# A change to a kernel

A Trainium2 kernel in raw Bass. Each change is traced through the code before it is run; then its result is given, and at the end why.

## The inputs

From the reference program:

~~~python
D_MODEL = 1024
BATCH = 1
SEQ = 256
DEPTH = 2
CHUNK = 64
Q_BLOCK = 128
N_MIXERS = 2
ATTN_HEADS = 8
ATTN_HEAD_DIM = D_MODEL // (2 * ATTN_HEADS)
ALIBI_MAX_BIAS = 8.0
MLSTM_INNER = 2 * D_MODEL
MLSTM_HEADS = 4
MLSTM_HEAD_DIM = MLSTM_INNER // MLSTM_HEADS
MLSTM_CONV = 4
QKV_BLOCK = 4
FFN_DENSE = ((8 * D_MODEL // 3 + 127) // 128) * 128
N_EXPERTS = 8
TOP_K = 2
FFN_EXPERT = 7 * D_MODEL // 2
N_ATTN_LAYERS = (DEPTH + 1) // 2
N_MLSTM_LAYERS = DEPTH // 2
NORM_EPS = 1e-6
kernel_name = 'hybrid_diffattn_mlstm_moe_trunk'
_drawn_inputs = setup_inputs
def setup_inputs(seed: int = 0) -> dict:
    key = jax.random.key(seed)
    ks = jax.random.split(key, 32)
    f32 = jnp.float32
    D, NA, NM = D_MODEL, N_ATTN_LAYERS, N_MLSTM_LAYERS
    DI, NH, DA = MLSTM_INNER, MLSTM_HEADS, ATTN_HEAD_DIM
    G = DI // QKV_BLOCK
    def nrm(k, shape, scale):
        return jax.random.normal(k, shape, f32) * scale
    b_gate = jnp.concatenate([nrm(ks[19], (NM, NH), 0.1),
                              jnp.linspace(3.0, 6.0, NH, dtype=f32)[None, :] + nrm(ks[20], (NM, NH), 0.1)], axis=-1)
    return {
        'x': nrm(ks[0], (BATCH, SEQ, D), 1.0),
        'c': nrm(ks[1], (BATCH, D), 1.0),
        'mod_w': nrm(ks[2], (DEPTH, D, 6 * D), D ** -0.5),
        'mod_b': nrm(ks[3], (DEPTH, 6 * D), 0.02),
        'norm_g': 1.0 + nrm(ks[4], (DEPTH, 4, D), 0.05),
        'attn_w_in': nrm(ks[5], (NA, D, 3 * D), D ** -0.5),
        'attn_w_out': nrm(ks[6], (NA, D, D), D ** -0.5),
        'attn_lambda': nrm(ks[7], (NA, 4, DA), 0.1),
        'attn_subln': 1.0 + nrm(ks[8], (NA, 2 * DA), 0.05),
        'ffn_w_gate': nrm(ks[9], (NA, D, FFN_DENSE), D ** -0.5),
        'ffn_w_up': nrm(ks[10], (NA, D, FFN_DENSE), D ** -0.5),
        'ffn_w_down': nrm(ks[11], (NA, FFN_DENSE, D), FFN_DENSE ** -0.5),
        'mlstm_w_in': nrm(ks[12], (NM, D, 2 * DI), D ** -0.5),
        'mlstm_conv_w': nrm(ks[13], (NM, MLSTM_CONV, DI), MLSTM_CONV ** -0.5),
        'mlstm_conv_b': nrm(ks[14], (NM, DI), 0.02),
        'mlstm_w_q': nrm(ks[15], (NM, G, QKV_BLOCK, QKV_BLOCK), QKV_BLOCK ** -0.5),
        'mlstm_w_k': nrm(ks[16], (NM, G, QKV_BLOCK, QKV_BLOCK), QKV_BLOCK ** -0.5),
        'mlstm_w_v': nrm(ks[17], (NM, G, QKV_BLOCK, QKV_BLOCK), QKV_BLOCK ** -0.5),
        'mlstm_w_gate': nrm(ks[18], (NM, 3 * DI, 2 * NH), (3 * DI) ** -0.5),
        'mlstm_b_gate': b_gate,
        'mlstm_skip': 1.0 + nrm(ks[21], (NM, DI), 0.05),
        'mlstm_norm': 1.0 + nrm(ks[22], (NM, DI), 0.05),
        'mlstm_w_out': nrm(ks[23], (NM, DI, D), DI ** -0.5),
        'moe_w_router': nrm(ks[24], (NM, D, N_EXPERTS), D ** -0.5),
        'moe_b_router': nrm(ks[25], (NM, N_EXPERTS), 0.01),
        'moe_w_gate': nrm(ks[26], (NM, N_EXPERTS, D, FFN_EXPERT), D ** -0.5),
        'moe_w_up': nrm(ks[27], (NM, N_EXPERTS, D, FFN_EXPERT), D ** -0.5),
        'moe_w_down': nrm(ks[28], (NM, N_EXPERTS, FFN_EXPERT, D), FFN_EXPERT ** -0.5),
    }
def setup_inputs(seed=0):
    import zlib
    import numpy as np
    out = dict(_drawn_inputs(seed))
    spreads = {}
    factors = {}
    for name, (base, spread) in spreads.items():
        noise = np.random.default_rng([zlib.crc32(name.encode()), seed]).standard_normal(out[name].shape)
        drawn = base * np.exp(spread * noise) if base else spread * noise
        out[name] = __import__('jax').numpy.asarray(drawn.astype(out[name].dtype))
    for name, factor in factors.items():
        out[name] = (out[name] * factor).astype(out[name].dtype)
    return out
~~~

## The kernel

This version passes the check below. Parts that the changes do not touch are left out, as marked.

~~~python
from collections import namedtuple
from contextlib import ExitStack
from functools import partial
import concourse.bass as bass
from concourse import mybir
ALU = mybir.AluOpType
ACT = mybir.ActivationFunctionType
F32 = mybir.dt.float32
I32 = mybir.dt.int32
U32 = mybir.dt.uint32
AX_X = mybir.AxisListType.X
P = 128
D = 1024
KT = D // P
S = 256
TT = S // P
# ... lines 17 to 21 left out
MH, MD = 4, 512
# ... lines 23 to 29 left out
EPS = 1e-6
# ... lines 31 to 37 left out
WC = 512
# ... lines 39 to 70 left out
FILLS = {}
# ... lines 72 to 80 left out
STAGES = {1: "ffn", 2: "x_m", 3: "moe"}
def fills_after_z(h):
    return FILLS["cell"] + (6 * h + 2 if h else 3)
EJ = FE // WC
# ... lines 85 to 89 left out
HALF = P // 2
THIRD = RANKS.index(3)
GROUPS = [[RANKS.index(r) for r in places] for places in ([1, 3, 5, 7], [2, 4, 6])]
WIDE_WIDTHS = list(range(P, S + 1, 16))
CHAIN_WIDTHS = [208, 176]
QUARTER = P // 4
SLIM_FROM = [2, 1]
SLIM_PLACES = [places[first] for places, first in zip(GROUPS, SLIM_FROM)]
# ... lines 98 to 102 left out
BASE = HALF * 3
Unit = namedtuple("Unit", "member round wide double first fill fills silu turn down downs")
Extra = namedtuple("Extra", "kind at half fill")
def chunk_parts(double):
    return [("gate", 0), ("gate", 1), ("up", 0), ("up", 1)] if double else [("gate", 0), ("up", 0)]
def down_parts(double):
    return [("down", 0), ("down", 1)] if double else [("down", 0)]
def chunk_place(part, half, first, double):
    n = DC if double else WC
    if part == "down":
        return None, None, first // WC + half
    return (slice(HK * half, HK * (half + 1)) if double else slice(0, KT)), slice(first, first + n), None
FIRST_PARTS = [(r, part, half) for r, (first, n) in enumerate(ROUNDS) for part, half in chunk_parts(n == DC)]
FIRST_PARTS += [(j, "down", 0) for j in range(EJ)]
FIRST_AT = {part: c for c, part in enumerate(FIRST_PARTS)}
def plan_groups():
    fill = silu = turn = down = 0
    plans, extras = [], []
    for g, places in enumerate(GROUPS):
        order = [(i, ORDER[g][:s].count(i)) for s, i in enumerate(ORDER[g])]
        assert sorted(order) == [(i, r) for i in range(len(places)) for r in range(len(ROUNDS) if i else EJ)] and order[-1][0]
        n = len(order)
        wide_end = order.index((0, EJ - 1)) + 1
# ... lines 126 to 132 stand in the diff
        units, more = [], {}
        for s in range(n + 1):
            if s < n:
                i, r = order[s]
                wide = i == 0
                double = not wide and r < LAST
                units.append(Unit(i, r, wide, double, r * (WC if wide else DC), fill, STEP if wide else 2 if double else 1, silu,
                                  turn, down, STEP if wide else 1))
                fill += units[-1].fills
                silu += STEP if wide else 1
                down += units[-1].downs
                turn += 0 if wide else 1
            more[s] = []
# ... lines 146 to 151 stand in the diff
UNITS, EXTRAS = plan_groups()
def extra_fills(g, kind):
    return [x.fill for s in sorted(EXTRAS[g]) for x in EXTRAS[g][s] if x.kind == kind]
def round_ahead(g, s):
    u = UNITS[g][s]
    return [i for i, v in enumerate(UNITS[g]) if v.member == u.member and v.round == u.round - 1][0]
def group_order(g):
    units = UNITS[g]
# ... lines 160 to 170 left out
GROUP_CHUNK = [{part: GROUP_BASE[g] + i for i, part in enumerate(group_order(g))} for g in range(2)]
# ... lines 172 to 175 left out
    for units in UNITS:
# ... lines 177 to 187 left out
def trunk(nc, a, out):
    with ExitStack() as ctx:
        def sb(name, shape, dt=F32):
            return ctx.enter_context(nc.sbuf_tensor(name, shape, dt))
        def sem(name):
            return ctx.enter_context(nc.semaphore(name))
# ... lines 194 to 197 left out
        gate_bc = flat_h[:, 0:D]
        scratch = flat_h[:, D:2 * D]
        ident = sb("ident", [P, P])
# ... lines 201 to 224 left out
        sq_sum = col(4 * TT)
        var = col(TT)
# ... lines 227 to 259 left out
        at = [0]
# ... lines 261 to 266 left out
        xn = area(2048, 0).rearrange("p (t d) -> p t d", t=TT)
        gated = xn
        halves = [slice(0, D // 2), slice(D // 2, D)]
# ... lines 270 to 308 left out
        y_sum = area(TT * D).rearrange("p (t d) -> p t d", t=TT)
# ... lines 310 to 330 left out
        yn = area(3 * WC).rearrange("p (i n) -> p i n", i=3)
        scat_w = selw
        scat_n = area(3 * S).rearrange("p (i s) -> p i s", i=3)
# ... lines 334 to 344 left out
        last_gated = [scratch, arena[:, 2048:2048 + D]]
# ... lines 346 to 348 left out
        ps = ctx.enter_context(nc.psum_tensor("ps", [P, 8, 512], F32))
# ... lines 350 to 385 left out
        sq_ready = sem("sq_ready")
        var_ready = sem("var_ready")
# ... lines 388 to 438 left out
        spread = sem("spread")
# ... lines 440 to 450 left out
        mulled = sem("mulled")
# ... lines 452 to 454 left out
        added = sem("added")
        group_spread = sem("group_spread")
# ... lines 457 to 467 left out
        any_scattered = sem("any_scattered")
        any_y = sem("any_y")
        any_copied = sem("any_copied")
        any_spread = sem("any_spread")
# ... lines 472 to 477 stand in the diff
            return xm[:, MK * h:MK * (h + 1), PAD:PAD + S]
        def head_weights(h):
            k = k_in[:, MK * h:MK * (h + 1), :].rearrange("p k s -> p (k s)")
            return k[:, 0:384], k[:, 384:768]
        def weights(matrix, first, n):
            if matrix.startswith("mod"):
                w = a["mod_w"][int(matrix[3])]
            else:
                w = {"attn_in": a["attn_w_in"], "attn_out": a["attn_w_out"], "gate": a["ffn_w_gate"],
                     "up": a["ffn_w_up"], "down": a["ffn_w_down"], "mlstm_in": a["mlstm_w_in"],
                     "mlstm_out": a["mlstm_w_out"]}[matrix][0]
            if matrix in ("attn_out", "down", "mlstm_out"):
                return w.rearrange("(k p) n -> p k n", p=P)[:, first:first + n, :]
            return w.rearrange("(k p) n -> p k n", p=P)[:, :, first:first + n]
        def down_rows(p):
            k = 2 * p
            i = [i for i, (m, f, n, r) in enumerate(PLAN) if m == "down" and f <= k < f + n][0]
            w = slot_down(i % SLOTS, PLAN[i][2])
            even, odd = w[:, k - PLAN[i][1]], w[:, k - PLAN[i][1] + 1]
            return i, even[:, 512:D], even[:, 0:512], odd[:, 512:D], odd[:, 0:512]
        SEVEN = {1: (FILLS["down"] + 1) % UB, 6: FILLS["down"] % UB, 2: (FILLS["down"] + 2) % UB, 5: 4, 3: 5, 7: 6, 4: 7}
# ... lines 499 to 505 left out
        def slot_down(s, k=DK):
            return ring[:, s, 0:k * D].rearrange("p (k n) -> p k n", n=D)
        order = {(m, f): i for i, (m, f, n, r) in enumerate(PLAN)}
# ... lines 509 to 540 left out
        def expert_chunk(sp, e, c):
# ... lines 542 to 549 left out
            if c in ASIDE:
                parts = aside[ASIDE.index(c)]
                n = HK // len(parts)
                for i, dst in enumerate(parts):
                    sp.dma_start(dst, src[:, i * n:(i + 1) * n]).then_inc(aside_landed[ASIDE.index(c)], 16)
# ... lines 555 to 591 left out
        def pool_program(pool):
# ... lines 593 to 632 left out
            def power(src, dst, width):
                pool.wait_ge(var_ready, powers.next())
# ... lines 635 to 643 left out
            for heads in (slice(0, TURNED), slice(TURNED, HEADS)):
                pool.wait_ge(var_ready, powers.next())
# ... lines 646 to 665 left out
            pool.tensor_copy(gate_bc, last_gate).then_inc(hx_ready, 2)
            for t in range(TT):
                tile_power(t)
        def act_program(act):
# ... lines 670 to 682 left out
            def normed_x(t):
                act.wait_ge(rstd_ready, t + 1)
                act.activation(xn[:, t], x[:, t], ACT.Copy, scale=rstd[:, t:t + 1]).then_inc(xn_ready, 1)
            def square(src, i):
                act.activation(squared[i % 4], src, ACT.Square, accum_out=sq_sum[:, i:i + 1]).then_inc(sq_ready, 1)
            def down_square(t, c):
                i = 2 * t + c
                act.activation(yw[:, t, halves[c]], squared[i], ACT.Square, accum_out=sq_sum[:, i:i + 1]).then_inc(sq_ready, 1)
            def modulate(n, t, k):
                b = ps[:, (FILLS[STAGES[n]] - 2 * TT + 2 * t) % UB]
                return act.activation(hT[:, k, t * P:(t + 1) * P], b[:, k * P:(k + 1) * P], ACT.Identity,
                                      scale=mul_c[:, n, k:k + 1], bias=modc[:, n // 2, 24 * (n % 2) + k:24 * (n % 2) + k + 1])
            def output_to_input(n, powers):
                done = 2 * TT * (n - 1)
                fills = FILLS[STAGES[n]] - 2 * TT
                for t in range(TT):
# ... lines 699 to 710 left out
                    if t:
                        act.wait_ge(u_full, fills + 1)
# ... lines 713 to 715 left out
                    act.activation(xn[:, t, halves[0]], x[:, t, halves[0]], ACT.Copy, scale=rstd[:, t:t + 1]).then_inc(xn_ready, 1)
# ... lines 717 to 719 left out
                act.wait_ge(u_full, fills + 3)
# ... lines 721 to 727 left out
            for t in range(TT):
                act.activation(xn[:, t], x[:, t], ACT.Square, accum_out=sq_sum[:, t:t + 1]).then_inc(sq_ready, 1)
# ... lines 730 to 812 left out
            act.nop().then_inc(silu_moe, 2)
            act.nop().then_inc(turn_free, 2)
            def expert(e, width):
# ... lines 816 to 853 left out
                        act.activation(eh[:, ft, 0:width], gate, ACT.Silu).then_inc(silu_moe, 1)
                act.wait_ge(freed, SLOTS + FIRST_RING)
                for st in range(tiles):
                    for n in range(tiles):
                        r = second_half(sw[st]) if n else slice(0, sw[st])
# ... lines 859 to 864 stand in the diff
                columns = lambda u: S if slim and u.member >= SLIM_FROM[g] else WC
                def hidden(u):
                    if u.wide:
                        for ft in range(STEP):
                            act.wait_ge(filled, u.fill + ft + 1)
                            if ft == 0 and u.round >= 2:
                                last = [v for v in units if v.wide][u.round - 2]
                                act.wait_ge(down_full, last.down + last.downs)
                            act.activation(ehw[u.round % 2][:, ft], ps[:, (u.fill + ft) % UB, 0:S], ACT.Silu).then_inc(silued, 1)
                    else:
# ... lines 875 to 877 left out
                        r = slice(0, P if u.double else HALF)
                        act.activation(hn[r, u.turn % 2, 0:columns(u)], ps[r, u.fill % UB, 0:columns(u)], ACT.Silu).then_inc(silued, 1)
                def turned_hidden(u):
                    act.wait_ge(turned, u.turn + 1)
                    earlier = [v for v in units if not v.wide and v.turn == u.turn - 2]
                    for v in earlier:
                        act.wait_ge(down_full, v.down + v.downs)
                    size = columns(u) if u.double else columns(u) // 2
                    act.activation(ehn[:, u.turn % 2, 0:size], ps[:, 6 + u.turn % 2, 0:size], ACT.Copy).then_inc(copied, 1)
                def scatters():
                    act.wait_ge(group_turned, g + 1)
                    act.activation(scat_w, ps[:, 4].rearrange("p (t s) -> p t s", t=TT), ACT.Copy)
                    narrow = len(GROUPS[g]) - 1
                    act.activation(scat_n[:, 0:2], ps[:, 5].rearrange("p (i s) -> p i s", i=2), ACT.Copy)\
                        .then_inc(group_scat, 1 if narrow > 2 else 2)
                    if narrow > 2:
                        act.activation(scat_n[:, 2], ps[:, 6, 0:S], ACT.Copy).then_inc(group_scat, 1)
                for s in range(n + 1):
                    if s < n and not units[s].wide:
                        hidden(units[s])
                    if s == 0:
                        scatters()
                    elif not units[s - 1].wide:
# ... lines 901 to 906 stand in the diff
                    v = ANY_UNIT[g] + s
                    for ft in range(2 * STEP if u.double else STEP):
                        act.wait_ge(any_full, ANY_FULL[v] + (ft // 2 * 2 + 2 if u.double else ft + 1))
                        if ft == 0 and s >= 2:
# ... lines 911 to 913 left out
                for i, cap in enumerate(CAPS[g]):
# ... lines 915 to 918 left out
                                   ACT.Copy).then_inc(any_scattered, 1)
                    act.wait_ge(any_y, m + 1)
                    for st in range(tiles):
                        for half in range(2):
# ... lines 923 to 928 stand in the diff
                by_slim = (SLIM_PLACES[g], [(QUARTER, partial(group, g, True)), (HALF, partial(group, g, False))])
# ... lines 930 to 938 stand in the diff
            return slice(P // 2, P // 2 + sw) if sw <= P // 2 else slice(0, sw)
        def gates_done(r, ft=None):
            if ft is None:
                return 2 + 2 * r + 1 if r < LAST else 2 + 2 * r + 2
# ... lines 943 to 958 left out
        def decide(eng, loaded, turns, inline, in_chain, chain_last):
            name = f"choice{choices.next()}"
            start = nc.cur_bb
            def compare(choice, path, prefix, found):
                place, options = choice
                later = []
                for w, chosen in options[:-1]:
                    here = nc.cur_bb
                    rest = f"{prefix}_over_{w}"
                    if isinstance(chosen, tuple):
                        later.append((f"{prefix}_{w}", f"{path}_{w}", here, chosen))
# ... lines 970 to 1011 left out
        def pe_program(pe):
# ... lines 1013 to 1054 left out
            def mod_turn(n):
                pe.wait_ge(mod_rows_ready, n)
                pe.transpose(ps[:, 6, 0:P], mod_rows, ident[:]).then_inc(mod_turned, 1)
            def transposes(src, ready, before):
                fills = [bank() for _ in range(KT // 2)]
# ... lines 1060 to 1067 left out
            def transposes_x(n):
                fills = [bank() for _ in range(2 * TT)]
# ... lines 1070 to 1092 left out
            def project(matrix, chunks, lhs, free, ahead=None):
                pe.wait_ge(t_free, free)
                last = chunks[-1][0] + chunks[-1][1] - 1
                for first, n in chunks:
# ... lines 1097 to 1100 left out
                    final = first + n - 1 == last
# ... lines 1102 to 1109 left out
                    else:
                        ins.then_inc(y_full if final else pe_read, 1)
# ... lines 1112 to 1212 left out
            def turn_heads(first, after, before):
                fills = [bank() for _ in range(first, after, 2)]
# ... lines 1215 to 1456 left out
            def expert(e, width):
# ... lines 1458 to 1473 left out
                def free_owed(ins):
                    if owed[0]:
                        ins.then_inc(freed, owed[0])
                        owed[0] = 0
# ... lines 1478 to 1575 left out
                def down(j):
# ... lines 1577 to 1630 left out
                ins.then_inc(spread, 1)
# ... lines 1632 to 1634 left out
            pe.nop().then_inc(step_full, 2)
            pe.nop().then_inc(turn_full, 2)
            def group(g, w, slim):
# ... lines 1638 to 1640 left out
                narrow = len(GROUPS[g]) - 1
# ... lines 1642 to 1649 left out
                def free_owed(ins):
                    if owed[0]:
                        ins.then_inc(freed, owed[0])
                        owed[0] = 0
# ... lines 1654 to 1670 left out
                def gathered(s, k):
                    if s == 0 and g == 0:
                        pe.wait_ge(group_x, max(k, units[0].fill % UB + UB) + 1)
                    elif s == k == 0:
                        pe.wait_ge(mulled, extra_fills(0, "near")[-1] + 1)
                def wide_step(s, part):
# ... lines 1677 to 1679 left out
                    for ft in range(STEP):
                        if half == 0 and u.fill + ft >= UB:
                            pe.wait_ge(mulled, u.fill + ft - UB + 1)
# ... lines 1683 to 1692 left out
                def double_step(s, part):
# ... lines 1694 to 1696 left out
                    if fill >= UB:
                        pe.wait_ge(mulled, fill - UB + 1)
# ... lines 1699 to 1713 left out
                def single_step(s):
# ... lines 1715 to 1717 left out
                    if u.fill >= UB:
                        pe.wait_ge(mulled, u.fill - UB + 1)
# ... lines 1720 to 1735 left out
                def turn(s):
                    u = units[s]
                    pe.wait_ge(mulled, u.fill + u.fills)
                    if u.turn >= 2:
                        pe.wait_ge(copied, u.turn - 1)
                    if s and units[s - 1].wide:
                        pe.wait_ge(added, units[s - 1].down + units[s - 1].downs)
# ... lines 1743 to 1750 left out
                def wide_down(s):
                    u = units[s]
                    wd = arrived(s, "down")
                    if u.down:
                        pe.wait_ge(added, u.down)
                    pe.wait_ge(mulled, u.fill + u.fills)
# ... lines 1757 to 1768 left out
                def narrow_down(s):
# ... lines 1770 to 1775 left out
                    if u.down:
                        pe.wait_ge(added, u.down)
# ... lines 1778 to 1791 left out
                def extra(x):
                    b = ps[:, x.fill % UB]
                    pe.wait_ge(mulled, x.fill - UB + 1)
                    if x.kind == "turn":
                        last = [v for v in units if v.wide][-1]
                        pe.wait_ge(added, last.down + last.downs)
# ... lines 1798 to 1802 left out
                    elif x.kind == "spread":
                        pe.wait_ge(mulled, extra_fills(g, "turn")[-1] + 1)
# ... lines 1805 to 1816 left out
                    else:
                        for j in range(2):
                            k = 2 * x.at + j
                            for t in range(TT):
                                ins = pe.matmul(b[:, j * S:j * S + 2 * HALF], xn[:, t, k * P:(k + 1) * P], sel_g[:, t, 0:2 * HALF],
                                                start=(t == 0), stop=(t == TT - 1))
                                if j == t == 0:
                                    free_owed(ins)
                    ins.then_inc(filled, 1)
                def spread_narrow():
                    pe.wait_ge(added, units[-1].down + units[-1].downs)
                    first_slim = SLIM_FROM[g] - 1 if slim else narrow
                    for t in range(TT):
                        for i in range(first_slim):
                            for half in range(2):
                                r = slice(half * HALF, (half + 1) * HALF)
                                ins = pe.matmul(ps[:, 4 + 2 * t + half], scat_n[r, i, t * P:(t + 1) * P], yn[r, i],
                                                start=(i == 0), stop=(i == narrow - 1))
                                if t == i == half == 0:
                                    free_owed(ins)
                        if not slim:
                            ins.then_inc(group_spread, 1)
                    if slim:
                        for phase in range(2):
                            if phase:
                                ins.then_inc(quarters_spread, 1)
                                pe.wait_ge(quarters_spread, g + 1)
                            for t in range(TT):
                                for i in range(first_slim, narrow):
                                    for half in range(2):
                                        q = 2 * half + phase
                                        r = slice(q * QUARTER, (q + 1) * QUARTER)
                                        ins = pe.matmul(ps[:, 4 + 2 * t + half, phase * S:(phase + 1) * S],
                                                        scat_n[r, i, t * P:(t + 1) * P], yn[r, i, 0:S], start=(i == phase == 0),
                                                        stop=(phase == 1 and i == narrow - 1))
                                        if first_slim == phase == t == half == 0 and i == 0:
                                            free_owed(ins)
                                if phase:
# ... lines 1855 to 1860 stand in the diff
                    elif s < n and units[s].double:
                        double_step(s, "gate")
                    elif s < n:
                        single_step(s)
                    if s == 0:
# ... lines 1866 to 1871 stand in the diff
                        double_step(s, "up")
                    for x in EXTRAS[g][s]:
                        extra(x)
                    if s and units[s - 1].wide:
# ... lines 1876 to 1882 stand in the diff
                offset = [sum(CAPS[g][:i]) for i in range(len(CAPS[g]))]
                base = ANY_UNIT[g]
                owed = [0]
                def arrived(s, part, half=0):
                    c = GROUP_CHUNK[g][(s, part, half)]
                    pe.wait_ge(landed[c % SLOTS], 16 * (PRE_USES + c // SLOTS + 1))
                    if part == "down":
                        return slot_down(c % SLOTS)
                    return slot_up(c % SLOTS, DC if units[s].double else WC)
                def free_owed(ins):
                    if owed[0]:
                        ins.then_inc(freed, owed[0])
                        owed[0] = 0
                def gather(i):
                    m = ANY_BASE[g] + i
                    pe.wait_ge(any_sel, m + 1)
                    for k in range(KT):
                        if KT * m + k >= UB:
                            pe.wait_ge(any_x, KT * m + k - UB + 1)
                        for t in range(TT):
                            ins = pe.matmul(ps[:, k % UB, 0:CAPS[g][i]], xn[:, t, k * P:(k + 1) * P], sel_a[:, t, 0:CAPS[g][i]],
                                            start=(t == 0), stop=(t == TT - 1))
                        ins.then_inc(any_gathered, 1)
                def step(s):
                    i = units[s].member
                    w = CAPS[g][i]
                    weights_in = [arrived(s, "gate"), arrived(s, "up")]
                    for ft in range(STEP):
                        for half, ws in enumerate(weights_in):
                            for k in range(KT):
                                ins = pe.matmul(ps[:, ft, half * S:half * S + w], ws[:, k, paired(ft)],
                                                xa[:, k, offset[i]:offset[i] + w], start=(k == 0), stop=(k == KT - 1))
                                if ft == half == k == 0:
                                    free_owed(ins)
# ... lines 1917 to 1937 left out
                def down(s):
# ... lines 1939 to 2010 left out
        def dve_program(dve):
# ... lines 2012 to 2015 left out
            sums = Count()
# ... lines 2017 to 2049 left out
            def variance(t):
                dve.wait_ge(sq_ready, sums.next())
                dve.tensor_scalar(var[:, t:t + 1], sq_sum[:, t:t + 1], 1.0 / D, EPS, ALU.mult, ALU.add).then_inc(var_ready, 1)
# ... lines 2053 to 2069 left out
            def first_square(i):
                dve.wait_ge(sq_ready, sums.next())
                link(dve.tensor_scalar(sq_sum[:, i:i + 1], sq_sum[:, i:i + 1], D * EPS, None, ALU.add))
            def second_square(t, i):
                dve.wait_ge(sq_ready, sums.next())
                dve.tensor_scalar(var[:, t:t + 1], sq_sum[:, i + 1:i + 2], sq_sum[:, i:i + 1], 1.0 / D, ALU.add, ALU.mult)\
                    .then_inc(var_ready, 1)
# ... lines 2077 to 2121 left out
            def output_to_input(n):
                layer, i = n // 2, n % 2
                fills = u.n
                u.next(2 * TT)
                def modulate(t, ks):
                    dve.wait_ge(u_full, fills + 2 * t + 2)
# ... lines 2128 to 2133 left out
                for t in range(TT):
# ... lines 2135 to 2159 left out
                    dve.tensor_scalar(xn[:, t, halves[1]], x[:, t, halves[1]], rstd[:, t:t + 1], None, ALU.mult).then_inc(xn_late, 1)
# ... lines 2161 to 2252 left out
            def spread_of(first, after):
                dve.wait_ge(o_ready, after)
                dve.tensor_scalar(var16[:, :, first:after], sq16[:, :, first:after], 1.0 / HD, EPS, ALU.mult, ALU.add)\
                    .then_inc(var_ready, 1)
# ... lines 2257 to 2376 left out
            def weigh(h):
# ... lines 2378 to 2383 left out
                emptied(dve.tensor_tensor_reduce(out=w[:, P:3 * P], in0=bank[:, P:3 * P], in1=dw[:, b, P:3 * P],
                                                 scale=float(MD) ** -0.5, scalar=0.0, op0=ALU.mult, op1=ALU.add,
                                                 accum_out=den[:, 1:2]))
# ... lines 2387 to 2393 left out
            def outputs(h):
# ... lines 2395 to 2406 left out
                dve.tensor_scalar(var, mean_var[:, :, 1], EPS, None, ALU.add).then_inc(var_ready, 1)
# ... lines 2408 to 2442 left out
            index, picks, weights_in = rt[:, :, 5], rt[:, :, 8:10], rt[:, :, 10:12]
# ... lines 2444 to 2508 left out
            def pick_group(g):
                for i, p in enumerate(GROUPS[g]):
# ... lines 2511 to 2514 left out
            def select_group(g):
                pick_group(g)
                for t in range(TT):
                    for i in range(1, len(GROUPS[g])):
                        dve.tensor_scalar(sel_g[:, t, HALF * (i - 1):HALF * i], slot_iota[:, 0:HALF], picked[:, g, i, t:t + 1],
# ... lines 2520 to 2523 left out
            def weigh_group(g, slim):
                for t in range(TT):
                    for i in range(1, len(GROUPS[g])):
                        copies = 4 if slim and i >= SLIM_FROM[g] else 2
# ... lines 2528 to 2533 left out
            def modulate(k, first, size, part):
                return dve.tensor_scalar(xq[:, k, first:first + size], part, mul_c[:, 3, k:k + 1], modc[:, 1, 24 + k:25 + k],
                                         ALU.mult, ALU.add)
            def gathered(first=0, after=KT):
# ... lines 2538 to 2548 stand in the diff
                columns = lambda u: S if slim and u.member >= SLIM_FROM[g] else WC
                weigh_group(g, slim)
                def products(u):
                    if u.wide:
                        for ft in range(STEP):
                            dve.wait_ge(silued, u.silu + ft + 1)
                            h = ehw[u.round % 2][:, ft]
                            dve.tensor_tensor(h, h, ps[:, (u.fill + ft) % UB, S:2 * S], ALU.mult).then_inc(mulled, 1)
                    else:
                        dve.wait_ge(silued, u.silu + 1)
                        dve.wait_ge(filled, u.fill + u.fills)
                        if u.double:
                            h, up = hn[:, u.turn % 2, 0:columns(u)], ps[:, (u.fill + 1) % UB, 0:columns(u)]
                        else:
                            h, up = hn[0:HALF, u.turn % 2, 0:columns(u)], ps[HALF:P, u.fill % UB, 0:columns(u)]
                        dve.tensor_tensor(h, h, up, ALU.mult).then_inc(mulled, u.fills)
                def sums(s):
                    u = units[s]
                    if u.round:
                        last = units[round_ahead(g, s)]
                        dve.wait_ge(added, last.down + last.downs)
                    elif u.wide:
                        dve.wait_ge(group_turned, g + 1)
                    for i, b in enumerate(range(KT // 2) if u.wide else [u.turn % 2]):
                        dve.wait_ge(down_full, u.down + i + 1)
                        y = ytw[:, b * 512:(b + 1) * 512] if u.wide else yn[:, u.member - 1, 0:columns(u)]
                        part = ps[:, 4 + b] if u.wide else ps[:, 4 + b, 0:columns(u)]
                        if u.round:
                            dve.tensor_tensor(y, y, part, ALU.add).then_inc(added, 1)
                        else:
                            dve.tensor_copy(y, part).then_inc(added, 1)
                def extra(x):
                    b = ps[:, x.fill % UB]
                    dve.wait_ge(filled, x.fill + 1)
                    part = slice(x.half * 512, (x.half + 1) * 512)
                    if x.kind == "turn":
                        ins = dve.tensor_copy(yw[:, x.at, part], b)
                    elif x.kind == "spread":
                        ins = dve.tensor_tensor(y_sum[:, x.at, part], y_sum[:, x.at, part], b, ALU.add)
                    elif x.kind == "gather":
                        ins = modulate(x.at, BASE, S, b[:, 0:S])
                    else:
                        for j in range(2):
                            ins = modulate(2 * x.at + j, 0, 2 * HALF, b[:, j * S:j * S + 2 * HALF])
                    ins.then_inc(mulled, 1)
                if g:
                    dve.wait_ge(group_added, g)
                for s in range(n + 1):
                    if s < n:
                        products(units[s])
                    for x in EXTRAS[g][s]:
                        extra(x)
                    if s:
# ... lines 2602 to 2617 stand in the diff
                n = len(units)
                offset = [sum(CAPS[g][:i]) for i in range(len(CAPS[g]))]
                base = ANY_UNIT[g]
                if g:
                    pick_group(g)
                for i, w in enumerate(CAPS[g]):
# ... lines 2624 to 2632 left out
                def sums(s):
                    u = units[s]
                    i = u.member
# ... lines 2636 to 2646 left out
                for s in range(n + 1):
# ... lines 2648 to 2657 left out
                    if s:
                        sums(s - 1)
                for i, w in enumerate(CAPS[g]):
# ... lines 2661 to 2670 left out
                    for t in range(TT):
                        for c in range(2):
                            r = slice(c * 512, (c + 1) * 512)
                            ins = dve.tensor_tensor(y_sum[:, t, r], y_sum[:, t, r], ps[:, 4 + 2 * t + c], ALU.add)
                    ins.then_inc(any_summed, 1)
                if g:
# ... lines 2677 to 2683 stand in the diff
                    first_gathered(P, width - P)
                if tiles == 1:
                    low = second_half(width)
                    for r in range(len(ROUNDS)):
# ... lines 2688 to 2711 left out
                else:
                    dve.nop().then_inc(half_ready, 1)
                dve.wait_ge(spread, e + 1)
                for t in range(TT):
                    for c in range(2):
                        ins = dve.tensor_copy(y_sum[:, t, c * 512:(c + 1) * 512], ps[:, 4 + 2 * t + c])
# ... lines 2718 to 2774 left out
~~~

## The check

Each version is built for the chip and then run in the instruction-level simulator with its race detector on. The run must end, and the outputs must be finite and agree with the reference within bounds. A version can fail by a data race, a semaphore race, a deadlock, NaN or inf, wrong values, a read of memory that it has not written, or a refusal by the build. The simulator fills memory that was never written with NaN and refuses most reads of bytes that still belong to an earlier tile. The race detector takes semaphore waits and drains, with what follows from them, as order. Queue order serves between TensorE's matmuls and transposes, except in the row-tile case below; on another engine it does not order a compute instruction's write after an earlier compute instruction's read, whatever the distance. It also counts as data races, when nothing orders them, two engines on one PSUM bank and 32-partition quadrant, reads included; two matmuls from different row tiles of one tiling mode into one bank and quadrant; and two Pool instructions in which different Q7 cores both read or both write the same 16 partitions, the cores being counted from each operand's start partition. A wait on an engine's compute instruction covers its earlier compute instructions. Most reads of SBUF or PSUM bytes last written under another tensor's name are refused, padding included.

## Change 1, to the kernel above

~~~diff
--- before.py
+++ after.py
@@ -126,7 +126,7 @@
         later = {s: [] for s in range(n + 1)}
         later[wide_end + 1] += [("turn", st, half) for st in range(TT) for half in range(2)]
         for t in range(TT):
-            later[min(wide_end + 2 + t, n)] += [("spread", t, half) for half in range(2)]
+            later[min(wide_end + 2 + t, n) if g == 0 else wide_end + 1] += [("spread", t, half) for half in range(2)]
         if g == 0:
             later[n - 1] += [("gather", k, 0) for k in range(KT // 2)]
             later[n] += [("gather", k, 0) for k in range(KT // 2, KT)] + [("near", i, 0) for i in range(KT // 2)]
@@ -146,6 +146,7 @@
             for kind, at, half in later[s]:
                 more[s].append(Extra(kind, at, half, fill))
                 fill += 1
+        assert g == 0 or not more[n - 1] + more[n]
         plans.append(units)
         extras.append(more)
     return plans, extras
@@ -472,6 +473,7 @@
         any_summed = sem("any_summed")
         quarters_spread = sem("quarters_spread")
         moe_done = sem("moe_done")
+        half_gated = sem("half_gated")
         def y_banks(t):
             return ps[:, 4 + 2 * t:6 + 2 * t].rearrange("p b n -> p (b n)")
         def z_in(h):
@@ -859,6 +861,9 @@
                         src = ps[r, 4 + 2 * st + n]
                         ins = act.activation(ye[0:sw[st], st, n * 512:(n + 1) * 512], src, ACT.Copy)
                 ins.then_inc(ye_ready, 1)
+            def mean_square(t, c, y):
+                act.activation(xn[:, t, halves[c]], y, ACT.Square, scale=float(D) ** -0.5,
+                               accum_out=sq_sum[:, 2 * t + c:2 * t + c + 1]).then_inc(sq_ready, 1)
             def group(g, slim):
                 units = UNITS[g]
                 n = len(units)
@@ -901,6 +906,12 @@
                         turned_hidden(units[s - 1])
                     if s < n and units[s].wide:
                         hidden(units[s])
+                if g:
+                    for t in range(TT):
+                        act.wait_ge(group_spread, TT * g + t + 1)
+                        mean_square(t, 0, ps[:, 2 * t])
+                        act.wait_ge(half_gated, t + 1)
+                        mean_square(t, 1, ps[:, 2 * t + 1])
             def any_group(g):
                 units = UNITS[g]
                 for s, u in enumerate(units):
@@ -923,6 +934,11 @@
                             ins = act.activation(any_yw[0:sw[st], st, half * 512:(half + 1) * 512], ps[0:sw[st], 2 * st + half],
                                                  ACT.Copy)
                     ins.then_inc(any_copied, 1)
+                if g:
+                    for t in range(TT):
+                        act.wait_ge(moe_done, t + 1)
+                        for c in range(2):
+                            mean_square(t, c, y_sum[:, t, halves[c]])
             loaded = loaded_counts(act)
             turns = [(0, [(w, partial(expert, 0, w)) for w in COARSE])]
             for g in range(2):
@@ -930,9 +946,6 @@
                 turns.append((THIRD, [(HALF, by_slim), (S, partial(any_group, g))]))
             decide(act, loaded, turns, lambda body: body.func is group or body.func is expert and body.args[1] <= P,
                    lambda body: body.args in [(0, HALF), (0, True), (1, True)], True)
-            for t in range(TT):
-                act.wait_ge(moe_done, t + 1)
-                act.activation(xn[:, t], y_sum[:, t], ACT.Square, accum_out=sq_sum[:, t:t + 1]).then_inc(sq_ready, 1)
         def shape_of(width):
             return (width + P - 1) // P, [min(width - t, P) for t in range(0, width, P)]
         def second_half(sw):
@@ -1855,6 +1868,43 @@
                                     ins.then_inc(group_spread, 1)
                     else:
                         pe.nop().then_inc(quarters_spread, 1)
+                def sum_in():
+                    pe.wait_ge(mulled, units[-1].fill + units[-1].fills)
+                    for t in range(TT):
+                        for half in range(2):
+                            pe.matmul(ps[:, 2 * t + half], ident[:], y_sum[:, t, half * 512:(half + 1) * 512], start=True, stop=False)
+                def spread_last(i, at):
+                    last = [v for v in units if v.member == i][-1]
+                    pe.wait_ge(added, last.down + last.downs)
+                    final = at == narrow - 1
+                    if slim:
+                        for phase in range(2):
+                            if phase:
+                                ins.then_inc(quarters_spread, 1)
+                                pe.wait_ge(quarters_spread, g + at + 1)
+                            for t in range(TT):
+                                for half in range(2):
+                                    q = 2 * half + phase
+                                    r = slice(q * QUARTER, (q + 1) * QUARTER)
+                                    ins = pe.matmul(ps[:, 2 * t + half, phase * S:(phase + 1) * S], scat_n[r, i - 1, t * P:(t + 1) * P],
+                                                    yn[r, i - 1, 0:S], start=False, stop=final and phase == 1)
+                                    if phase == t == half == 0:
+                                        free_owed(ins)
+                                if final and phase:
+                                    ins.then_inc(group_spread, 1)
+                    else:
+                        for t in range(TT):
+                            for half in range(2):
+                                r = slice(half * HALF, (half + 1) * HALF)
+                                ins = pe.matmul(ps[:, 2 * t + half], scat_n[r, i - 1, t * P:(t + 1) * P], yn[r, i - 1],
+                                                start=False, stop=final)
+                                if t == half == 0:
+                                    free_owed(ins)
+                            if final:
+                                ins.then_inc(group_spread, 1)
+                        pe.nop().then_inc(quarters_spread, 1)
+                finished = sorted(range(1, narrow + 1), key=lambda i: [v.member for v in units][::-1].index(i), reverse=True)
+                assert g == 0 or SLIM_FROM[g] == 1
                 for s in range(n + 1):
                     if s < n and units[s].wide:
                         wide_step(s, "gate")
@@ -1866,6 +1916,11 @@
                         turn_selections()
                     elif not units[s - 1].wide:
                         turn(s - 1)
+                    if g and s == n - 1:
+                        sum_in()
+                    elif g and s == n:
+                        for at, i in enumerate(finished[:-1]):
+                            spread_last(i, at)
                     if s < n and units[s].wide:
                         wide_step(s, "up")
                     elif s < n and units[s].double:
@@ -1876,7 +1931,10 @@
                         wide_down(s - 1)
                     elif s:
                         narrow_down(s - 1)
-                spread_narrow()
+                if g:
+                    spread_last(finished[-1], narrow - 1)
+                else:
+                    spread_narrow()
             def any_group(g):
                 units = UNITS[g]
                 n = len(units)
@@ -2538,11 +2596,13 @@
                 for k in range(first, after):
                     dve.wait_ge(group_gathered, k + 1)
                     modulate(k, 0, BASE + S, ps[:, k % UB, 0:BASE + S]).then_inc(group_x, 1)
-            def gated_sum(t):
-                dve.wait_ge(moe_done, t + 1)
-                dve.tensor_tensor(last_gated[t], y_sum[:, t], gate_bc, ALU.mult)
-                dve.wait_ge(sq_ready, sums.n + t + 1)
-                dve.tensor_scalar(var[:, t:t + 1], sq_sum[:, t:t + 1], 1.0 / D, EPS, ALU.mult, ALU.add).then_inc(var_ready, 1)
+            def gated_half(t, c, y):
+                return dve.tensor_tensor(last_gated[t][:, halves[c]], y, gate_bc[:, halves[c]], ALU.mult)
+            squares_before = sums.n
+            def last_variance(t):
+                dve.wait_ge(sq_ready, squares_before + 2 * t + 2)
+                dve.tensor_scalar(var[:, t:t + 1], sq_sum[:, 2 * t:2 * t + 1], sq_sum[:, 2 * t + 1:2 * t + 2], EPS, ALU.add, ALU.add)\
+                    .then_inc(var_ready, 1)
             def group(g, slim):
                 units = UNITS[g]
                 n = len(units)
@@ -2602,16 +2662,20 @@
                         sums(s - 1)
                     if s == 4 and g == 0:
                         select_group(1)
-                dve.wait_ge(mulled, extra_fills(g, "spread")[-1] + 1)
-                for t in range(TT):
-                    dve.wait_ge(group_spread, TT * g + t + 1)
-                    for c in range(2):
-                        r = slice(c * 512, (c + 1) * 512)
-                        ins = dve.tensor_tensor(y_sum[:, t, r], y_sum[:, t, r], ps[:, 4 + 2 * t + c], ALU.add)
-                    if g:
-                        ins.then_inc(moe_done, 1)
-                        gated_sum(t)
-                if g == 0:
+                if g:
+                    for t in range(TT):
+                        dve.wait_ge(group_spread, TT * g + t + 1)
+                        gated_half(t, 1, ps[:, 2 * t + 1]).then_inc(half_gated, 1)
+                        dve.wait_ge(sq_ready, squares_before + 2 * t + 1)
+                        gated_half(t, 0, ps[:, 2 * t])
+                        last_variance(t)
+                else:
+                    dve.wait_ge(mulled, extra_fills(g, "spread")[-1] + 1)
+                    for t in range(TT):
+                        dve.wait_ge(group_spread, t + 1)
+                        for c in range(2):
+                            r = slice(c * 512, (c + 1) * 512)
+                            ins = dve.tensor_tensor(y_sum[:, t, r], y_sum[:, t, r], ps[:, 4 + 2 * t + c], ALU.add)
                     ins.then_inc(group_added, 1)
             def any_group(g):
                 units = UNITS[g]
@@ -2677,7 +2741,10 @@
                     dve.wait_ge(any_summed, ANY_BASE[1] + len(CAPS[1]))
                     dve.nop().then_inc(moe_done, TT)
                     for t in range(TT):
-                        gated_sum(t)
+                        dve.wait_ge(moe_done, t + 1)
+                        for c in range(2):
+                            gated_half(t, c, y_sum[:, t, halves[c]])
+                        last_variance(t)
             def expert(e, width):
                 tiles, sw = shape_of(width)
                 if tiles == 2:
~~~

### Trace

1. Hunks in order.
   - `plan_groups`: for g=1 the four `spread` extras move to slot `wide_end + 1`. A new assert requires g=1 to have no extras in slots n-1 and n.
   - New semaphore `half_gated`.
   - ACT: `mean_square` writes an `xn` half and `sq_sum[:, 2t+c]`. It is called in `group(1)` on PSUM banks 0-3 and in `any_group(1)` on `y_sum`. The loop after `decide` is removed.
   - PE: `sum_in` (ident times `y_sum` into banks 0-3), `spread_last`, `finished`, and the calls at s = n-1, at s = n and after the loop.
   - DVE: `gated_half`, `squares_before`, `last_variance`, a new tail of `group`, a new tail of `any_group`.

2. Extras at one slot. For g=1 slot `wide_end+1` holds turn fills f..f+3, then spread fills f+4..f+7. Can PE wait on something DVE has not reached? PE's spread waits `mulled` for the last turn, and DVE runs `products(units[s])` and then the same extras in the same order. The gate and up fills that `products` needs are issued before PE's extras. The turn also waits `added` of the last wide unit, whose down ran at s = `wide_end` on PE and whose `sums` ran in that slot on DVE. No cycle. The new assert depends on `ORDER`, which is left out. With 3 members in `GROUPS[1]` it needs at least two slots of work after `wide_end+1`; the printed lines do not contradict that.

3. Which banks are fills? `SEVEN` maps the other entries to 4..7 and three to `% UB`, while y uses 4+ and turns use 6+, so UB is 4. `sum_in` therefore takes all four fill banks. Does any fill follow it? `order[-1]` is the last occurrence of a narrow member, so its round is the last one, and `double = not wide and r < LAST` is false. `single_step(n-1)` runs before `sum_in` and no "up" step follows. Extras in n-1 and n are excluded by the assert. `turn` uses 6-7 and `narrow_down` 4-5. Closed.

4. Does `sum_in` overwrite unread data? It waits `mulled >= units[-1].fill + units[-1].fills`. That DVE product waits `silued`, so ACT's read of the gate is covered, and the wait covers all earlier DVE work, including the spread additions into `y_sum`. Group 0's addition into `y_sum` precedes these by `dve.wait_ge(group_added, g)`. RAW and bank sharing are both ordered.

5. Does the wait in `sum_in` deadlock? PE at s = n-1: `single_step(n-1)`, `turn(n-2)`, `sum_in`, `narrow_down(n-2)`. ACT at s = n-1 does `hidden(n-1)` before `turned_hidden(n-2)`. DVE does `products(n-1)` before `sums(n-2)`. DVE's previous item, `sums(n-3)`, needs the down of n-3, issued at PE s = n-2. So the product needs nothing behind `sum_in`. At s = n, `spread_last(finished[0], 0)` waits `added` for a unit no later than n-2, whose down is already issued and whose `sums` is in DVE's slot n-1 at the latest. Closed.

6. Order in `finished`: a member's index in the reversed list, sorted descending, puts the earliest finisher first and `units[-1].member` last. With narrow=2, `finished[:-1]` has one member, at=0, and the final call has at=1. Each `yn[:, i-1]` is complete at its wait.

7. Slim row tiles. Bank 2t+half gets q = 2*half, then q = 2*half+1. Within a call the phase-0 increment and wait separate them. `quarters_spread` is 1 after group 0; at=0 makes it 2 and waits 1+0+1=2; at=1 makes it 3 and waits 3. New question: phase 1 of at=0 (rows 32-63) and phase 0 of at=1 (rows 0-31) hit the same bank. What separates them? The at=1 call begins with `pe.wait_ge(added, last.down + last.downs)` for `units[-1]`. Its `added` comes from DVE after `down_full` of `narrow_down(n-1)`, a PE instruction issued after all the at=0 matmuls, and a wait on it covers the earlier ones. Ordered. Phase 0 of at=1 against phase 1 of at=1 has its own wait. Non-slim keeps half 0 on rows 0-63 and half 1 on rows 64-127, in different banks. The ident matmul is the full 128-row mode, so it is no different row tile of the same mode.

8. Accumulation bits. `start=True` covers a whole bank of 512 columns; the Trainium skill's PSUM page says later writes without `first_mm` add where the bit is set. All later ones have `start=False`, in slim also for columns 0:S and S:2S. No further start touches banks 0-3. `stop` never falls on phase-0 columns in slim; the same page states that `last_mm` has no effect. Values are y_sum plus both members, each once.

9. `free_owed`. `narrow_down(n-1)` leaves new debt and the at=1 call flushes it at its first matmul. That matmul follows the last weight reader in PE order. Nothing is lost.

10. ACT and DVE at the end. `group_spread` is 2 after group 0, and g=1 gives 3 after banks 0-1 and 4 after banks 2-3. For t=0 ACT reads bank 0 while DVE reads bank 1. DVE increments `half_gated` to 1, then ACT reads bank 1. DVE waits `squares_before+1`, which is ACT's completion on bank 0, then reads bank 0. For t=1 it is banks 2 and 3, with thresholds 4, 2 and +3. No bank has two readers at once, and PE's t=1 matmuls are in banks 2-3. No circular wait: each engine's first read needs only `group_spread`.

11. `squares_before = sums.n` is taken at definition, before `def group`, whose inner `sums` is local. Is it stale? It stands after the router lines that use `rt`, hence after the norm that feeds them. ACT now gives two increments per t, and `last_variance` waits +2 and +4. Whether left-out lines call `sums.next()` in between is not visible; nothing printed does.

12. Arithmetic: Square with scale D^-0.5 gives y²/D; two columns plus EPS equal the old variance. `tensor_scalar` takes a [P,1] pointer and an immediate, the form `second_square` mixes in the other order. `sq_sum` has 4*TT = 8 columns and 0..3 are used. In `group(1)` `gated_half` has one PSUM and one SBUF input, legal on the Vector engine.

13. Buffers. ACT writes `xn` after `group_spread` 3 or 4, so PE's gather reads of `xn` are done. `last_gated` is written at the same `group_spread` values as before. The later `var_ready` increment covers both `gated_half` writes. `gate_bc` is read no earlier than before relative to `group_spread`.

14. Removed `moe_done` increments in `group(1)`: the printed waiters were ACT's loop (removed) and `gated_sum` (removed). `any_group` still has `nop().then_inc(moe_done, TT)` with ACT and DVE waiting 1 and 2. Other waiters would have to be in left-out lines.

15. Weighing: the riskiest access is the second member's phase 0 in slim, another row tile into banks 0-3; it is closed by `pe.wait_ge(added, last.down + last.downs)`. Remaining doubt lies in left-out lines (`ORDER`, other `moe_done` waiters). The forecast is that the version passes.

Verdict before the run: it passes the check (chance of passing: 83 in 100).

### Result

The version passed the check. It also gave the right result on a Trainium2 chip.

## Why change 1 passed

A near version failed with a data race:

~~~text
PsumBankConflict: PSUM bank conflict (core 0): Activation READ(ps) and the earlier DVE READ(ps) both use PSUM bank 0, partitions 0-31, and nothing orders them: the earlier instruction is DVE instruction #1020 and engine Activation is only synchronized with DVE instructions through #1019.
Prior Instruction I-77782 : DVE TensorTensor wait:S[group_spread]>=3 out=[dt.float32@hT_set+1024:[[2048, 128], [1, 1024]]] in=[dt.float32@ps_set:[[4096, 128], [1, 1024]], dt.float32@hT_set:[[2048, 128], [1, 1024]]] op=AluOpType.mult 
[cut]
~~~

From that version to this one (the hunks that bear on the fault; 2 others are left out):

~~~diff
--- before.py
+++ after.py
@@ -474,8 +474,7 @@
         quarters_spread = sem("quarters_spread")
         moe_done = sem("moe_done")
+        half_gated = sem("half_gated")
         def y_banks(t):
             return ps[:, 4 + 2 * t:6 + 2 * t].rearrange("p b n -> p (b n)")
-        def final_y(t):
-            return ps[:, 2 * t:2 * t + 2].rearrange("p b n -> p (b n)")
         def z_in(h):
             return xm[:, MK * h:MK * (h + 1), PAD:PAD + S]
@@ -863,6 +862,7 @@
                         ins = act.activation(ye[0:sw[st], st, n * 512:(n + 1) * 512], src, ACT.Copy)
                 ins.then_inc(ye_ready, 1)
-            def square_of(t, y):
-                act.activation(xn[:, t], y, ACT.Square, accum_out=sq_sum[:, t:t + 1]).then_inc(sq_ready, 1)
+            def mean_square(t, c, y):
+                act.activation(xn[:, t, halves[c]], y, ACT.Square, scale=float(D) ** -0.5,
+                               accum_out=sq_sum[:, 2 * t + c:2 * t + c + 1]).then_inc(sq_ready, 1)
             def group(g, slim):
                 units = UNITS[g]
@@ -910,5 +910,7 @@
                     for t in range(TT):
                         act.wait_ge(group_spread, TT * g + t + 1)
-                        square_of(t, final_y(t))
+                        mean_square(t, 0, ps[:, 2 * t])
+                        act.wait_ge(half_gated, t + 1)
+                        mean_square(t, 1, ps[:, 2 * t + 1])
             def any_group(g):
                 units = UNITS[g]
@@ -2594,8 +2597,11 @@
                     dve.wait_ge(group_gathered, k + 1)
                     modulate(k, 0, BASE + S, ps[:, k % UB, 0:BASE + S]).then_inc(group_x, 1)
-            def gated_sum(t, y):
-                dve.tensor_tensor(last_gated[t], y, gate_bc, ALU.mult)
-                dve.wait_ge(sq_ready, sums.n + t + 1)
-                dve.tensor_scalar(var[:, t:t + 1], sq_sum[:, t:t + 1], 1.0 / D, EPS, ALU.mult, ALU.add).then_inc(var_ready, 1)
+            def gated_half(t, c, y):
+                return dve.tensor_tensor(last_gated[t][:, halves[c]], y, gate_bc[:, halves[c]], ALU.mult)
+            squares_before = sums.n
+            def last_variance(t):
+                dve.wait_ge(sq_ready, squares_before + 2 * t + 2)
+                dve.tensor_scalar(var[:, t:t + 1], sq_sum[:, 2 * t:2 * t + 1], sq_sum[:, 2 * t + 1:2 * t + 2], EPS, ALU.add, ALU.add)\
+                    .then_inc(var_ready, 1)
             def group(g, slim):
                 units = UNITS[g]
@@ -2660,5 +2666,8 @@
                     for t in range(TT):
                         dve.wait_ge(group_spread, TT * g + t + 1)
-                        gated_sum(t, final_y(t))
+                        gated_half(t, 1, ps[:, 2 * t + 1]).then_inc(half_gated, 1)
+                        dve.wait_ge(sq_ready, squares_before + 2 * t + 1)
+                        gated_half(t, 0, ps[:, 2 * t])
+                        last_variance(t)
                 else:
                     dve.wait_ge(mulled, extra_fills(g, "spread")[-1] + 1)
~~~

The easiest place to break is the end of `group(1)`. After `group_spread` reaches 3, both ACT and DVE must read banks 0 and 1. After 4, both must read banks 2 and 3.

The near version let both read at once. `square_of(t, final_y(t))` and `gated_sum(t, final_y(t))` each covered two banks behind the same `group_spread` wait. The message names DVE #1020, a 1024-column read of `ps` waiting only `group_spread>=3`. ACT was synchronized only through #1019, so its read of bank 0 was unordered.

The deciding rule is in the message and the PSUM page: two engines on one bank and 32-partition quadrant collide, two reads included. The page measured wrong read data on trn2 for such pairs. The near version on a chip: not run.

This version gives each engine one bank at a time. ACT takes bank `2 * t` and DVE takes `2 * t + 1`. Then `act.wait_ge(half_gated, t + 1)` holds ACT off the odd bank until DVE has finished it. `dve.wait_ge(sq_ready, squares_before + 2 * t + 1)` holds DVE off the even bank until ACT has finished it. Each engine's first read waits only on PE, so the exchange has no cycle.

PE writes nothing more to a pair once its `group_spread` value is posted, because the last writes for `t=1` go to banks 2 and 3.

The trace in hindsight. The forecast was right. Step 10 decided it: it ran the bank exchange for both `t` and found no bank with two readers, which is the near version's fault. Step 7 closed the row-tile order through `added`.

Step 12 is false in "the form `second_square` mixes in the other order". Both calls take a `sq_sum` input column, then a `sq_sum` pointer, then an immediate; `1.0 / D` and `EPS` stand in the same place. What differs is the value of the immediate, the second operation, and which of the two columns is the input and which the pointer.

Left-out lines carried part of step 2 (`ORDER`), step 3 (`LAST`), step 9 (the debt of `narrow_down`), step 11 (calls of `sums.next()`) and step 14 (other `moe_done` waiters). The pass settles these for the paths that ran; the printed result does not say which those were.

To carry over. When a sum moves from SBUF to PSUM and two engines then both read it, check every shared bank and quadrant for an order between the readers, because two reads collide there too. Splitting by bank needs a wait in each direction before the engines swap.
